# A change to a kernel

A Trainium2 kernel in raw Bass. Each change is traced through the code before it is run; then its result is given, and at the end why.

## The inputs

From the reference program:

~~~python
D_MODEL = 1024
BATCH = 1
SEQ = 256
DEPTH = 4
N_MIXERS = 3
Q_BLOCK = 128
RMS_EPS = 1e-6
SB_HEADS = 16
SB_HEAD_DIM = D_MODEL // SB_HEADS
S5_GROUP = 16
S5_GROUPS = D_MODEL // S5_GROUP
S5_STATE = 64
S5_DT_MIN = 1e-3
S5_DT_MAX = 1e-1
MLA_HEADS = 16
MLA_NOPE = 64
MLA_ROPE = 32
MLA_V = 64
MLA_Q_RANK = 384
MLA_KV_RANK = 256
ROPE_THETA = 10000.0
D_FF = 2816
N_EXPERTS = 8
TOP_K = 2
D_FF_EXPERT = 1408
N_SB = (DEPTH + 2) // 3
N_S5 = (DEPTH + 1) // 3
N_MLA = DEPTH // 3
N_DENSE = (DEPTH + 1) // 2
N_MOE = DEPTH // 2
kernel_name = 'hybrid_stickbreak_s5_mla_moe_trunk'
~~~

The reference program's inputs, by name, type and shape:

~~~text
x: float32 [1, 256, 1024]
norm_mix: float32 [4, 1024]
norm_ffn: float32 [4, 1024]
final_norm: float32 [1024]
sb_w_qkv: float32 [2, 1024, 3072]
sb_w_o: float32 [2, 1024, 1024]
s5_lambda_re: float32 [1, 64, 64]
s5_lambda_im: float32 [1, 64, 64]
s5_log_dt: float32 [1, 64]
s5_b_re: float32 [1, 64, 64, 16]
s5_b_im: float32 [1, 64, 64, 16]
s5_c_re: float32 [1, 64, 16, 64]
s5_c_im: float32 [1, 64, 16, 64]
s5_d: float32 [1, 1024]
s5_w_glu: float32 [1, 1024, 2048]
mla_w_in: float32 [1, 1024, 672]
mla_q_norm: float32 [1, 384]
mla_w_q_b: float32 [1, 384, 1536]
mla_kv_norm: float32 [1, 256]
mla_w_kv_b: float32 [1, 256, 2048]
mla_w_o: float32 [1, 1024, 1024]
ffn_w_gate_up: float32 [2, 1024, 5632]
ffn_w_down: float32 [2, 2816, 1024]
moe_w_router: float32 [2, 1024, 8]
moe_b_router: float32 [2, 8]
moe_w_gate_up: float32 [2, 8, 1024, 2816]
moe_w_down: float32 [2, 8, 1408, 1024]
~~~

## The kernel

This version passes the check below. Parts that the changes do not touch are left out, as marked.

~~~python
from contextlib import ExitStack
import numpy as np
import concourse.bass as bass
from concourse import mybir
F32 = mybir.dt.float32
F32R = mybir.dt.float32r
U32 = mybir.dt.uint32
I32 = mybir.dt.int32
ALU = mybir.AluOpType
ACT = mybir.ActivationFunctionType
AX = mybir.AxisListType
P = 128
D = 1024
L = 256
TT = L // P
KC = D // P
EPS = 1e-6
HEADS, HD = 16, 64
PAIRS = HEADS // 2
NOPE, ROPE, MV = 64, 32, 64
QR, KVR = 384, 256
QH = NOPE + ROPE
# ... lines 23 to 26 left out
W = 384
SLOT = KC * W
RAW, SPL = 4, 3
NEG = -1.0e30
CAP = P
C_ID, C_POW, C_TRI, C_ONE, C_CAUSAL, C_IOTA, C_LOWER, C_ONES, C_COS, C_SIN, C_SEL = (
# ... lines 33 to 50 left out
    half = ROPE // 2
# ... lines 52 to 75 left out
        both = (w + P) // 2
# ... lines 77 to 90 left out
    base = {}
# ... lines 92 to 103 left out
        base[name] = len(pieces)
    DCOLS = widths(D)
# ... lines 106 to 125 left out
    for half in range(2):
# ... lines 127 to 136 left out
def lay_out_weights(inputs):
    pieces, _ = weight_pieces()
    laid = np.zeros((len(pieces), P, SLOT), np.float32)
    for p0, (name, ix, r0, nr, c0, nc_) in enumerate(pieces):
# ... lines 141 to 143 left out
def hybrid_trunk(nc, consts, gain_cols, w_all, x_in, norm_mix, norm_ffn, final_norm, lam_re_in, lam_im_in,
                 log_dt_in, s5_bc, s5_skip, mla_q_norm, mla_kv_norm, w_router,
                 b_router, moe_w_gate_up, moe_w_down, out):
    pieces, base = weight_pieces()
    DCOLS = widths(D)
    GU_D, GU_E = widths(FF), widths(FE)
    MOE_PIECES = 3 * len(GU_E)
    assert MOE_PIECES % RAW == 0 and MOE_PIECES % SPL == 0
    NP = len(pieces)
    with ExitStack() as ctx:
# ... lines 154 to 156 left out
        def sem(name):
            sems[name] = ctx.enter_context(nc.semaphore(name))
            return sems[name]
        PS = ctx.enter_context(nc.psum_tensor("PS", [P, 8, 512], F32))
        psf = PS[:].rearrange("p b n -> p (b n)")
        raw = [sb(f"raw{i}", [P, SLOT]) for i in range(RAW)]
        whi = [sb(f"whi{i}", [P, SLOT], F32R) for i in range(SPL)]
        wlo = [sb(f"wlo{i}", [P, SLOT], F32R) for i in range(SPL)]
        x = sb("x", [P, TT, D])
        hT_hi = sb("hT_hi", [P, KC, L], F32R)
        hT_lo = sb("hT_lo", [P, KC, L], F32R)
        gain = sb("gain", [P, D])
# ... lines 169 to 177 left out
        ident = cst[:, C_ID:C_ID + P]
# ... lines 179 to 243 left out
        raw_in = [sem(f"raw_in{i}") for i in range(RAW)]
        hi_done = sem("hi_done")
        lo_done = sem("lo_done")
        w_used = sem("w_used")
        x_in_s = [sem(f"x_in{t}") for t in range(TT)]
# ... lines 249 to 255 stand in the diff
        nrm_tp, nrm_hi, nrm_lo = sem("nrm_tp"), sem("nrm_hi"), sem("nrm_lo")
        out_s = sem("out_s")
        m_wr, m_wg, m_hi, m_lo = sem("m_wr"), sem("m_wg"), sem("m_hi"), sem("m_lo")
        CHAIN_V = [0]
        def split3(pe, o, st, mv, start, stop):
            (sh, sl), (mh, mlw) = st, mv
            pe.matmul(o, sh, mlw, start=start, stop=False, skip_group_check=True)
            pe.matmul(o, sl, mh, start=False, stop=False, skip_group_check=True)
            return pe.matmul(o, sh, mh, start=False, stop=stop, skip_group_check=True)
        def wpiece(p, k, w):
            v = [q[p % SPL][:, 0:k * w].rearrange("p (k w) -> p k w", k=k) for q in (whi, wlo)]
            return v[0], v[1]
        def at(pair, *ix):
            return pair[0][ix], pair[1][ix]
        TAB0 = base["s5"] + RAW - 1
        assert KC % RAW == 0
        def table(c):
            return raw[(TAB0 + c) % RAW]
        def table_in(eng, c):
            eng.wait_ge(raw_in[(TAB0 + c) % RAW], 16 * ((TAB0 + c) // RAW + 1))
        def psize(p0):
            return pieces[p0][3] // P * pieces[p0][5]
        def load_piece(sp, p0, de=0):
# ... lines 279 to 285 stand in the diff
            sp.dma_start(raw[p0 % RAW][:, 0:n], src[:, 0:n]).then_inc(raw_in[p0 % RAW], 16)
        def split_hi(act, p0, de=0):
            if p0 >= NP:
                return
            n = psize(p0)
            act.wait_ge(raw_in[p0 % RAW], 16 * (p0 // RAW + 1 + (KC // RAW if p0 >= TAB0 else 0))
                        + 16 * (MOE_PIECES // RAW) * de)
            if p0 >= SPL:
                act.wait_ge(w_used, p0 - SPL + 1 + MOE_PIECES * de)
            act.activation(whi[p0 % SPL][:, 0:n], raw[p0 % RAW][:, 0:n], ACT.Copy).then_inc(hi_done, 1)
        def split_lo(dve, p0, de=0):
# ... lines 297 to 319 stand in the diff
            else:
                g = (norm_mix if n % 2 == 0 else norm_ffn)[n // 2]
            return g.rearrange("(a d) -> a d", a=1).to_broadcast([P, D])
        def sp_program(sp):
            sp.dma_start(cst[:, 0:C_FIRST], consts[:, 0:C_FIRST]).then_inc(cst_in, 16)
# ... lines 325 to 332 stand in the diff
                    s5_taps_load(sp, 0)
                    s5_powers_load(sp, 0)
                if p0 == base["sb0"] + 9 + SPL + RAW:
# ... lines 336 to 339 left out
                for c in range(1, KC):
                    if p0 == base["dense0"] + ND["g", c] + SPL + RAW:
# ... lines 342 to 360 left out
        def moe_loads(sp, m):
            b = base[f"moe{m}"]
            with sp.Fori(0, NE) as e:
                for s in range(MOE_PIECES):
                    load_piece(sp, b + s, e)
        def x_ready(eng, n, t):
            if n == 0:
                eng.wait_ge(x_in_s[t], 16)
            else:
                eng.wait_ge(x_up, TT * (n - 1) + t + 1)
        STAGES = ["sb0", "dense0", "s5", "moe0", "mla", "dense1", "sb1", "moe1"]
        def held_back(n, count):
            return range(base[STAGES[n]] + SPL - count, base[STAGES[n]] + SPL) if 1 <= n < 8 else ()
        WHOLE = {2: 0, 8: 1}
        ROUTED = (3, 7)
# ... lines 376 to 383 stand in the diff
        CHUNK_AT.update({3: ((4, 0), (5, 0), (6, 0), (7, 0), (4, 1), (5, 1), (6, 1), (7, 1)),
                         7: ((6, 0), (7, 0), (4, 0), (1, 0), (0, 0), (2, 0), (3, 0), (5, 0))})
        JUNK, MOST = mo["yg"], 6 * P
        def chunk(n, k):
            bank, half = CHUNK_AT[n][k]
            return PS[:, bank, half * L:half * L + L]
        def gain_of(n, k):
            return gain_t[:, n * KC + k:n * KC + k + 1]
        def turn_x(pe, n, ks):
            for k in ks:
                bank, half = CHUNK_AT[n][k]
                if half:
                    k0 = CHUNK_AT[n].index((bank, 0))
                    if n not in ROUTED:
                        pe.wait_ge(nrm_lo, LO0[n] + k0 + 1)
                    elif k0 % 2:
                        pe.wait_ge(nrm_lo, LO0[n] + k0 // 2 + 1)
                    else:
                        pe.wait_ge(nrm_hi, HI0[n] + k0 // 2 + 1)
                for t in range(TT):
                    i = pe.transpose(PS[:, bank, half * L + t * P:half * L + (t + 1) * P],
                                     x[:, t, k * P:(k + 1) * P], ident)
                i.then_inc(nrm_tp, 1)
# ... lines 407 to 416 left out
        def xT_act(act, n, ks):
            for k in ks:
                act.wait_ge(nrm_tp, TP0[n] + k + 1)
                act.activation(xT[:, k, :], chunk(n, k), ACT.Copy).then_inc(nrm_hi, 1)
        def xT_dve(dve, n, ks):
            for k in ks:
                dve.wait_ge(nrm_tp, TP0[n] + k + 1)
                dve.tensor_copy(xT[:, k, :], chunk(n, k)).then_inc(nrm_lo, 1)
        def rows_hi(act, n, t):
            act.wait_ge(nrm_rs, TT * n + t + 1)
            act.activation(mo["hh"][:, t, :], x[:, t, :], ACT.Copy, scale=stat[:, 2, t:t + 1]).then_inc(m_hi, 1)
        def rows_lo(dve, n, t):
            dve.wait_ge(m_hi, TT * (n // 4) + t + 1)
            dve.scalar_tensor_tensor(out=mo["hl"][:, t, :], in0=x[:, t, :], scalar=stat[:, 2, t:t + 1],
                                     in1=mo["hh"][:, t, :].bitcast(F32), op0=ALU.mult, op1=ALU.subtract).then_inc(m_lo, 1)
        def norm_act(act, n):
# ... lines 433 to 444 left out
            if n not in WHOLE:
                if n == 0:
# ... lines 447 to 455 stand in the diff
                for p0 in held_back(n, 1):
                    split_hi(act, p0)
# ... lines 458 to 463 left out
            for j in range(4):
                act.wait_ge(nrm_tp, TP0[n] + j + 1)
                act.activation(s5m["hTf"][:, 2 * j:2 * j + 2, :].rearrange("p k l -> p (k l)"), PS[:, j, :],
                               ACT.Copy).then_inc(nrm_hi, 1)
# ... lines 468 to 472 left out
        def mean_most(dve, ts):
            CHAIN_V[0] += 1
            dve.tensor_scalar(stat[:, 1, ts], stat[:, 3, ts], 1.0 / D, EPS, ALU.mult, ALU.add).then_inc(chain_v, 1)
            dve.wait_ge(chain_v, CHAIN_V[0])
# ... lines 477 to 482 stand in the diff
                dve.wait_ge(nrm_sq, SQ0[n] + SQS[n])
# ... lines 484 to 496 stand in the diff
                        dve.wait_ge(nrm_rs, TT * n + t + 1)
                        dve.tensor_scalar(RS_DIAG[:, t, :], ident, stat[:, 2, t:t + 1], None, ALU.mult)\
# ... lines 499 to 503 left out
            for t in range(TT):
# ... lines 505 to 507 left out
                dve.scalar_tensor_tensor(out=h[:, t, :], in0=x[:, t, :], scalar=stat[:, 2, t:t + 1],
                                         in1=gain[:], op0=ALU.mult, op1=ALU.mult).then_inc(nrm_h, 1)
# ... lines 510 to 518 left out
        def gain_after_sb(pool, a, n):
            pool.wait_ge(at_q, PAIRS * (a + 1))
            pool.wait_ge(at_k, PAIRS * (a + 1))
            pool.dma_start(gain[:], gain_src(n)).then_inc(gain_in, 16)
        def keep_warm(pe, bank, count):
# ... lines 524 to 540 stand in the diff
                for t in range(TT):
                    x_ready(pe, n, t)
                turn_x(pe, n, range(KC))
                return
            keep_warm(pe, WARM_BANK[n], 4)
            for t in range(TT):
                pe.wait_ge(nrm_h, TT * WHOLE[n] + t + 1)
                for k in range(KC):
                    o = (k % 2) * L + t * P
                    i = pe.transpose(PS[:, k // 2, o:o + P], h[:, t, k * P:(k + 1) * P], ident)
                    if t == TT - 1 and k % 2:
                        i.then_inc(nrm_tp, 1)
            keep_warm(pe, 7, 2)
        def hT_ready(pe, n, k=KC - 1):
            pe.wait_ge(nrm_lo, LO0[n] + k + 1)
        def late_turns(pe, n):
            for t in range(TT):
                x_ready(pe, n, t)
            turn_x(pe, n, range(KC))
        def proj_pe(pe, b0, ready, n):
            for i, (c0, w) in enumerate(DCOLS):
# ... lines 562 to 585 stand in the diff
                    p = b0 + i
                    if t == 0:
                        piece_ready(pe, p)
                    wp = wpiece(p, KC, w)
                    for k in range(KC):
# ... lines 591 to 597 stand in the diff
                    last.then_inc(w_used if t else p_half, 1)
        def routed_proj_dve(dve, b0):
            def add(i, t):
                c0, w = DCOLS[i]
                return dve.tensor_tensor(x[:, t, c0:c0 + w], x[:, t, c0:c0 + w], PS[:, 2 * i + t, 0:w], ALU.add)
            for i in range(len(DCOLS)):
# ... lines 604 to 612 left out
            add(1, 1).then_inc(x_most, 1)
# ... lines 614 to 617 left out
            add(2, 1).then_inc(x_up, 1)
        def routed_proj_act(act, b0):
# ... lines 620 to 626 stand in the diff
                split_hi(act, b0 + i + SPL)
        at_q, at_k, at_va, at_vd = sem("at_q"), sem("at_k"), sem("at_va"), sem("at_vd")
# ... lines 629 to 636 left out
        QKW = [w // P for _, w in DCOLS]
# ... lines 638 to 642 left out
        RS_DIAG, RS_ROW = att["az0"][:, :, 0:P], gain[:, 0:L]
        def first_columns(pe, p, norm):
            wp = wpiece(p, KC, W)
            def part(c, ks):
                for k in ks:
                    last = split3(pe, qk_bank(0, c), at(wp, slice(None), k, slice(c * P, (c + 1) * P)),
# ... lines 649 to 670 stand in the diff
            for t in range(TT):
                pe.wait_ge(rs_diag, 2 * (norm // 6) + t + 1)
                last = pe.matmul(PS[:, 0, t * P:(t + 1) * P], ones, RS_DIAG[:, t, :], start=(t == 0), stop=(t == TT - 1),
                                 skip_group_check=True)
            last.then_inc(rs_bc, 1)
        def sb_pe(pe, a, n):
            b0 = base[f"sb{a}"]
            norm = n
            for s in range(2):
                for i, (c0, w) in enumerate(DCOLS):
                    p = b0 + 3 * s + i
                    wp = wpiece(p, KC, w)
# ... lines 683 to 687 left out
                    if n in (2, 3, 4):
                        pe.wait_ge(at_q, NB * a + sum(QKW[:n - 1]))
                    elif n == 5:
                        pe.wait_ge(at_k, NB * a + QKW[0])
# ... lines 692 to 696 left out
            def v_columns(i):
# ... lines 698 to 700 left out
                wp = wpiece(p, KC, w)
# ... lines 702 to 714 left out
            def scores(i):
# ... lines 716 to 723 left out
                for j in range(2):
                    r = slice(j * HD, (j + 1) * HD)
                    z = PS[:, ZB[i % 3] + j, :]
                    pe.matmul(z[:, 0:L], KT[r, i, 0:P], QT[r, i, 0:L], start=True, stop=False,
                              skip_group_check=True)
                    last = pe.matmul(z[:, L:L + P], KT[r, i, P:L], QT[r, i, P:L], start=False, stop=False,
                                     skip_group_check=True)
                last.then_inc(at_z, 1)
            def tails(i):
                pe.wait_ge(at_m, PAIRS * a + i + 1)
                sp = SP_[i % 2]
                for j in range(2):
# ... lines 736 to 738 left out
                    last = pe.matmul(z[:, L:L + P], negtri, sp[:, j, L:L + P], start=False, stop=True,
                                     skip_group_check=True)
                last.then_inc(at_c, 1)
            def values(i):
# ... lines 743 to 748 left out
                for j in range(2):
# ... lines 750 to 753 left out
                    last = pe.matmul(o[:, P:L], VV[:, 1, c], w[:, j, L:L + P], start=False, stop=True,
                                     skip_group_check=True)
# ... lines 756 to 769 left out
            ready = lambda k: pe.wait_ge(at_ol, PAIRS * a + k + 1)
# ... lines 771 to 774 left out
        def sb_act(act, a, n):
# ... lines 776 to 804 left out
            for i in range(1, PAIRS + 2):
# ... lines 806 to 818 left out
                if i >= 2:
                    k = i - 2
                    act.wait_ge(at_pv, PAIRS * a + k + 1)
                    act.activation(hT_hi[:, k, :], PS[:, 6 + k % 2, 0:L], ACT.Copy).then_inc(at_oh, 1)
# ... lines 823 to 826 left out
        def sb_dve(dve, a, n):
            b0 = base[f"sb{a}"]
            def link(ins):
                CHAIN_V[0] += 1
                ins.then_inc(chain_v, 1)
                dve.wait_ge(chain_v, CHAIN_V[0])
# ... lines 833 to 870 left out
            for i in range(2, PAIRS + 2):
# ... lines 872 to 875 left out
                dve.tensor_tensor(hT_lo[:, k, :], PS[:, 6 + k % 2, 0:L], hT_hi[:, k, :].bitcast(F32),
                                  ALU.subtract).then_inc(at_ol, 1)
                if i == PAIRS:
                    split_lo(dve, b0 + 8 + SPL)
                if a == 0:
# ... lines 881 to 887 stand in the diff
            def strict(t):
                for j in range(2):
                    v = t[:, j, :].rearrange("p (c q) -> p c q", q=P)[:, 0:3:2, :]
                    last = pool.affine_select(out=v, in_=v, compare_op=ALU.is_gt, fill=0.0, base=0,
# ... lines 892 to 906 left out
        ND, NX = numbered(JD), numbered(len(GU_E))
        def turn_at(j):
            return (4 if j == 1 else 2) * 512
        def dense_pe(pe, f, n):
            b0 = base[f"dense{f}"]
            def gate_or_up(kind, j):
                p, w = b0 + ND[kind, j], GU_D[j][1]
                piece_ready(pe, p)
                wp = wpiece(p, KC, w)
                bank = 0 if kind == "g" else 2
                by_chunk = kind == "g" and j == 0
                for t, k in [(t, k) for k in range(KC) for t in range(TT)] if by_chunk else \
# ... lines 919 to 925 stand in the diff
                                  at(wp, slice(None), k, slice(None)), k == 0, k == KC - 1)
                last.then_inc(w_used, 1)
            def last_down(i, half):
                p, kc = b0 + ND["d", i], GU_D[i][1] // P
                if half == 0:
                    piece_ready(pe, p)
                    pe.wait_ge(f_lo, JD * f + i + 1)
                wp = wpiece(p, kc, D)
                for t in range(TT):
                    for c in range(kc):
                        s = slice(c * L + t * P, c * L + (t + 1) * P)
                        last = split3(pe, PS[:, 4 + 2 * t + half, :], (AHI[i % 2][:, s], ALO[i % 2][:, s]),
# ... lines 938 to 943 left out
            for j in range(JD + 2):
# ... lines 945 to 962 left out
                elif 2 <= j:
# ... lines 964 to 967 left out
                    wp = wpiece(p, kc, D)
# ... lines 969 to 1005 left out
        def dense_dve(dve, f, n):
            b0 = base[f"dense{f}"]
            def low_part(j):
                m = GU_D[j][1] // P * L
                dve.wait_ge(f_hi, JD * f + j + 1)
                dve.tensor_tensor(ALO[j % 2][:, 0:m], psf[:, turn_at(j + 1):turn_at(j + 1) + m],
                                  AHI[j % 2][:, 0:m].bitcast(F32), ALU.subtract).then_inc(f_lo, 1)
            for j in range(JD):
# ... lines 1014 to 1018 left out
                if f == 0 and j >= 1:
                    s5_powers_dve(dve, j)
# ... lines 1021 to 1024 left out
                dve.wait_ge(f_silu, JD * f + j + 1)
                for t in range(TT):
                    i = dve.scalar_tensor_tensor(out=ff["act"][:, t, 0:w], in0=PS[:, 2 + t, 0:w],
# ... lines 1028 to 1033 stand in the diff
            split_lo(dve, b0 + ND["u", JD - 1] + SPL)
            if f == 0:
                s5_taps_dve(dve, JD - 1)
# ... lines 1037 to 1073 left out
        def glink(pool, ins):
            RG[0] += 1
            ins.then_inc(chain_g, 1)
# ... lines 1077 to 1150 left out
        def s5_turns_dve(dve, part):
# ... lines 1152 to 1156 left out
            def link(ins):
                k[0] += 1
                ins.then_inc(chain_v, 1)
                dve.wait_ge(chain_v, k[0])
# ... lines 1161 to 1263 left out
        def s5_powers_dve(dve, c):
            k = [CHAIN_V[0]]
            def link(ins):
                k[0] += 1
                ins.then_inc(chain_v, 1)
                dve.wait_ge(chain_v, k[0])
            o, pa = ff["g_out"][:, T_G].rearrange("p (r q i o) -> p r q i o", r=4, q=2, i=5), ff["t_pow"]
            cn_ = ff["t_bt"][:, 256:512].rearrange("p (r q o) -> p r q o", r=4, q=2)
            tmp = ff["g_tmp"][:].rearrange("p (r i o) -> p r i o", r=4, i=4)
            if c == 0:
                dve.wait_ge(s5_pa, 1)
            else:
                dve.wait_ge(s5_gw, 16 * c)
            dve.wait_ge(s5_gd, c + (c == 0))
            dve.wait_ge(s5_cn, 16 * (c + 1))
            shape = [P, 4, 4, 32]
            cr, ci = (cn_[:, :, q, :].rearrange("p r (a o) -> p r a o", a=1).to_broadcast(shape) for q in range(2))
            pr, pi = (pa[:, 4 * c:4 * c + 4, q, :].rearrange("p r (i a) -> p r i a", a=1).to_broadcast(shape)
                      for q in range(2))
            dve.tensor_copy(o[:, :, :, 0, :], cn_)
            dve.tensor_tensor(o[:, :, 0, 1:5, :], cr, pr, ALU.mult)
            link(dve.tensor_tensor(tmp, ci, pi, ALU.mult))
            dve.tensor_tensor(o[:, :, 1, 1:5, :], cr, pi, ALU.mult)
            link(dve.tensor_tensor(o[:, :, 0, 1:5, :], o[:, :, 0, 1:5, :], tmp, ALU.subtract))
            link(dve.tensor_tensor(tmp, ci, pr, ALU.mult))
            dve.tensor_tensor(o[:, :, 1, 1:5, :], o[:, :, 1, 1:5, :], tmp, ALU.add).then_inc(s5_gp, 1)
            CHAIN_V[0] = k[0]
        def s5_taps_dve(dve, c):
            k = [CHAIN_V[0]]
            def link(ins):
                k[0] += 1
                ins.then_inc(chain_v, 1)
                dve.wait_ge(chain_v, k[0])
# ... lines 1297 to 1310 left out
            dve.tensor_tensor(o[:, :, 1], o[:, :, 1], tmp, ALU.subtract).then_inc(s5_gd, 1)
        def s5_pe(pe):
            hTf, xx, kb = s5m["hTf"], s5m["xx"], s5m["kb"]
            by4 = lambda a: a.rearrange("p (k i) -> p k i", i=4)
            def inputs(c):
                table_in(pe, c)
                if c == 0:
                    pe.wait_ge(nrm_hi, HI0[2] + 4)
# ... lines 1319 to 1328 left out
            def kernels(c):
# ... lines 1330 to 1332 left out
                for q in range(2):
                    for r in range(4):
                        last = pe.matmul(PS[32 * r:32 * r + 32, 6, 0:P], b[:, r, q, :],
                                         g[:, r, q, 0:4, :].rearrange("p i o -> p (i o)"), start=(q == 0), stop=(q == 1),
                                         skip_group_check=True)
# ... lines 1338 to 1367 left out
            b0 = base["s5"]
            for i, (c0, w) in enumerate(DCOLS):
                for q in range(2):
                    p = b0 + 2 * i + q
                    piece_ready(pe, p)
                    if i == 2 and q == 0:
                        pe.wait_ge(s5_pr, 1)
# ... lines 1375 to 1381 stand in the diff
                                pe.wait_ge(s5_yl, k + 1)
                            last = split3(pe, PS[:, 4 * (i % 2) + 2 * q + t, 0:w],
                                          at((hT_hi, hT_lo), slice(None), k, slice(t * P, (t + 1) * P)),
                                          at(wp, slice(None), k, slice(None)), k == 0, k == KC - 1)
# ... lines 1386 to 1388 left out
        def s5_act(act):
# ... lines 1390 to 1393 left out
            for i in range(KC + 2):
                if i >= 2:
# ... lines 1396 to 1402 left out
                    act.activation(hT_hi[:, k, :], s5m["yt"][:, k % 2, :], ACT.Copy).then_inc(s5_yh, 1)
                if i < KC:
                    if i >= 2:
                        act.wait_ge(s5_cv, i - 1)
                    act.activation(s5m["dd"][:, i % 2, :], ident, ACT.Copy, scale=dT[:, i:i + 1]).then_inc(s5_dd, 1)
                    act.wait_ge(s5_k, i + 1)
                    for r in range(4):
                        v = slice(32 * r, 32 * r + 32)
                        last = act.activation(s5m["kb"][v, i % 2, :, v], PS[v, 6, 0:P].rearrange("p (d o) -> p d o", d=4),
                                              ACT.Copy)
                    last.then_inc(s5_ke, 1)
# ... lines 1414 to 1420 stand in the diff
                if i >= 1:
                    act.wait_ge(s5_pr, i)
# ... lines 1423 to 1434 left out
        def s5_dve(dve):
            vk = [CHAIN_V[0]]
            def mark(ins):
                vk[0] += 1
                ins.then_inc(chain_v, 1)
# ... lines 1440 to 1448 left out
            for c in range(KC):
# ... lines 1450 to 1460 left out
                for q, ready in enumerate((n, n2)):
                    dve.wait_ge(chain_v, ready)
                    z = mark(dve.tensor_tensor_scan(zz[:, q, :], d, vv[:, q, :], 0.0, ALU.mult, ALU.add))
                for q in range(2):
                    dve.wait_ge(chain_v, z - 1 + q)
# ... lines 1466 to 1469 left out
                dve.wait_ge(chain_v, n)
                now, then = slice(1, 64), slice(0, 63)
                dve.tensor_tensor(xx[:, c % 2, 0, :, now], k3(pp[:, 0, 0, :])[:, :, then], k3(pp[:, 1, 1, :])[:, :, then], ALU.add)
                dve.tensor_tensor(xx[:, c % 2, 1, :, now], k3(pp[:, 1, 0, :])[:, :, then], k3(pp[:, 0, 1, :])[:, :, then],
                                  ALU.subtract).then_inc(s5_x, 1)
# ... lines 1475 to 1478 left out
            def link(ins):
                dve.wait_ge(chain_v, mark(ins))
            b0 = base["s5"]
            for i, (c0, w) in enumerate(DCOLS):
# ... lines 1483 to 1489 left out
                dve.wait_ge(s5_pr, i + 1)
                for t in range(TT):
# ... lines 1492 to 1498 stand in the diff
            CHAIN_V[0] = vk[0]
            dve.wait_ge(nrm_sq, SQ0[3] + 2)
# ... lines 1501 to 1533 left out
        def s5_loads(sp):
            for c in range(KC):
                sp.wait_ge(s5_tw[c % 2], 16 * (c // 2 + 1))
# ... lines 1537 to 1543 stand in the diff
        m_ge, m_ovf = sem("m_ge"), sem("m_ovf")
        m_pe, m_dve = sem("m_pe"), sem("m_dve")
# ... lines 1546 to 1576 left out
        def moe_pe(pe, m, n):
# ... lines 1578 to 1583 left out
            for k in range(KC):
                if k % 2:
                    pe.wait_ge(nrm_lo, LO0[n] + k // 2 + 1)
                else:
                    pe.wait_ge(nrm_hi, HI0[n] + k // 2 + 1)
                r = slice(32 * (k % 4), 32 * (k % 4) + 32)
                last = pe.matmul(PS[r, 1, 0:L], wr[:, k, :], xT[:, k, :], start=(k < 4), stop=(k >= 4),
                                 skip_group_check=True)
# ... lines 1592 to 1600 left out
            pe.matmul(PS[:, 2, 0:2 * NE], lower, sel[:].rearrange("p t e -> p (t e)"), start=True, stop=False,
                      skip_group_check=True)
# ... lines 1603 to 1607 left out
            def gather(e, banks, up_read=None):
# ... lines 1609 to 1612 left out
                for k in range(KC):
# ... lines 1614 to 1616 left out
                    for t in range(TT):
                        mv = mo["pick"][:, t].rearrange("p i s -> p (i s)")
                        pe.matmul(o, mo["hh"][:, t, k * P:(k + 1) * P], mv, start=(t == 0), stop=False, skip_group_check=True)
                        last = pe.matmul(o, mo["hl"][:, t, k * P:(k + 1) * P], mv, start=False, stop=(t == TT - 1),
                                         skip_group_check=True)
                    if k % 2:
                        last.then_inc(ex.gr, 1)
            def scatter():
                for q, bank in enumerate((1, 6, 7, 4)):
# ... lines 1626 to 1628 left out
                    pe.matmul(PS[:, bank, :], mo["put"][:, t, :], mo["ylo"][:, c], start=True, stop=False,
                              skip_group_check=True)
                    pe.matmul(PS[:, bank, :], mo["put"][:, t, :], mo["yhi"][:, c], start=False, stop=True,
                              skip_group_check=True).then_inc(ex.sc, 1)
            def expert(e, first, last_e, par):
                g = NE * m + e
                def gate_or_up(kind, j):
                    p, de = moe_split(m, e, NX[kind, j])
                    w = GU_E[j][1]
                    piece_ready(pe, p, de)
                    wp = wpiece(p, KC, w)
# ... lines 1640 to 1653 left out
                def down(j, between=None):
                    p, de = moe_split(m, e, NX["d", j])
# ... lines 1656 to 1663 left out
                    wp = wpiece(p, kc, D)
# ... lines 1665 to 2084 left out
        HG = HEADS // 2
# ... lines 2086 to 2225 left out
        def mla_act(act):
# ... lines 2227 to 2242 left out
            for i in range(2):
# ... lines 2244 to 2257 left out
                for j in range(0, 4, 2):
                    act.wait_ge(l_qt, 4 * i + j + 1)
                    act.activation(qTm[:, HG * i + 2 * j:HG * i + 2 * j + 2, :],
                                   PS[0:QH, 4 + j, :].rearrange("p (a l) -> p a l", a=2), ACT.Copy).then_inc(l_qe, 1)
            for i in range(HEADS + 5):
                if i < HEADS:
# ... lines 2264 to 2267 left out
                    for t, (c, w) in enumerate(((0, P), (P, L))):
                        ins = act.activation(pb[:, c:c + w], PS[:, i % 3, c:c + w], ACT.Exp,
                                             bias=ml["nm"][:, i % 4, t:t + 1], scale=MLA_SCALE,
                                             accum_out=ml["sm"][:, i, t:t + 1])
                    ins.then_inc(l_p, 1)
# ... lines 2273 to 2281 left out
        def mla_dve(dve):
# ... lines 2283 to 2285 left out
            def link(ins):
                k[0] += 1
                ins.then_inc(chain_v, 1)
                dve.wait_ge(chain_v, k[0])
# ... lines 2290 to 2370 left out
            def out_lo(g):
                dve.wait_ge(l_oh, g + 1)
                dve.tensor_tensor(hT_lo[:, 2 * g:2 * g + 2, :].rearrange("p k l -> p (k l)"), PS[:, 3, :],
                                  hT_hi[:, 2 * g:2 * g + 2, :].rearrange("p k l -> p (k l)").bitcast(F32),
                                  ALU.subtract).then_inc(l_ol, 1)
# ... lines 2376 to 2388 left out
                if i >= 8 and i % 4 == 0:
                    out_lo(i // 4 - 2)
# ... lines 2391 to 2403 stand in the diff
            s5_setup_act(act)
            s5_setup_act2(act)
# ... lines 2406 to 2418 left out
            norm_act(act, 7)
            moe_act(act, 1, 7)
# ... lines 2421 to 2426 stand in the diff
            sb_dve(dve, 0, 0)
            norm_dve(dve, 1)
# ... lines 2429 to 2443 left out
        def _(pool):
# ... lines 2445 to 2471 left out
        def _(pe):
# ... lines 2473 to 2504 left out
~~~

## The check

Each version is built for the chip and then run in the instruction-level simulator with its race detector on. The run must end, and the outputs must be finite and agree with the reference within bounds. A version can fail by a data race, a semaphore race, a deadlock, NaN or inf, wrong values, a read of memory that it has not written, or a refusal by the build. The simulator fills memory that was never written with NaN and refuses most reads of bytes that still belong to an earlier tile.

## Change 1, to the kernel above

~~~diff
--- before.py
+++ after.py
@@ -249,7 +249,9 @@
         cst_in, cst2_in, cols_in = sem("cst_in"), sem("cst2_in"), sem("cols_in")
         gain_in = sem("gain_in")
         x_up, x_most, p_half = sem("x_up"), sem("x_most"), sem("p_half")
-        first_hi, first_lo = sem("first_hi"), sem("first_lo")
+        MORE = 3
+        first_in = [sem(f"first_in{i}") for i in range(MORE)]
+        p_chunk = sem("p_chunk")
         rs_diag, rs_bc = sem("rs_diag"), sem("rs_bc")
         chain_v, chain_g = sem("chain_v"), sem("chain_g")
         nrm_sq, nrm_ms, nrm_rs, nrm_h = sem("nrm_sq"), sem("nrm_ms"), sem("nrm_rs"), sem("nrm_h")
@@ -279,7 +281,7 @@
             if TAB0 <= p0 < base["moe0"]:
                 sp.wait_ge(s5_o, p0 + 1 - TAB0 + KC - RAW)
             elif p0 >= RAW:
-                sp.wait_ge(lo_done, p0 - RAW + 1 + MOE_PIECES * de)
+                sp.wait_ge(lo_done, p0 - RAW + 1 + MORE + MOE_PIECES * de)
             n = psize(p0)
             src = w_all[p0] if type(de) is int else \
                 w_all[bass.ds(p0 + MOE_PIECES * de, 1)].rearrange("a p n -> (a p) n")
@@ -297,23 +299,21 @@
             if p0 >= NP:
                 return
             n = psize(p0)
-            dve.wait_ge(hi_done, p0 + 1 + MOE_PIECES * de)
+            dve.wait_ge(hi_done, p0 + 1 + MORE + MOE_PIECES * de)
             dve.tensor_tensor(wlo[p0 % SPL][:, 0:n], raw[p0 % RAW][:, 0:n],
                               whi[p0 % SPL][:, 0:n].bitcast(F32), ALU.subtract).then_inc(lo_done, 1)
-        FIRST = psize(0) // 2
-        def split_first_hi(act):
-            act.wait_ge(raw_in[0], 16)
-            act.activation(whi[0][:, 0:FIRST], raw[0][:, 0:FIRST], ACT.Copy).then_inc(first_hi, 1)
-            act.activation(whi[0][:, FIRST:2 * FIRST], raw[0][:, FIRST:2 * FIRST], ACT.Copy).then_inc(hi_done, 1)
-        def split_first_lo(dve):
-            dve.wait_ge(first_hi, 1)
-            dve.tensor_tensor(wlo[0][:, 0:FIRST], raw[0][:, 0:FIRST], whi[0][:, 0:FIRST].bitcast(F32), ALU.subtract)\
-                .then_inc(first_lo, 1)
-            dve.wait_ge(hi_done, 1)
-            dve.tensor_tensor(wlo[0][:, FIRST:2 * FIRST], raw[0][:, FIRST:2 * FIRST],
-                              whi[0][:, FIRST:2 * FIRST].bitcast(F32), ALU.subtract).then_inc(lo_done, 1)
+        FIRST = psize(0) // (MORE + 1)
+        def first_part(i):
+            return slice(i * FIRST, (i + 1) * FIRST)
+        def split_first_hi(act, i):
+            act.wait_ge(first_in[i] if i < MORE else raw_in[0], 16)
+            act.activation(whi[0][:, first_part(i)], raw[0][:, first_part(i)], ACT.Copy).then_inc(hi_done, 1)
+        def split_first_lo(dve, i):
+            dve.wait_ge(hi_done, i + 1)
+            dve.tensor_tensor(wlo[0][:, first_part(i)], raw[0][:, first_part(i)],
+                              whi[0][:, first_part(i)].bitcast(F32), ALU.subtract).then_inc(lo_done, 1)
         def piece_ready(pe, p0, de=0):
-            pe.wait_ge(lo_done, p0 + 1 + MOE_PIECES * de)
+            pe.wait_ge(lo_done, p0 + 1 + MORE + MOE_PIECES * de)
         def gain_src(n):
             if n == 8:
                 g = final_norm
@@ -325,8 +325,12 @@
             for t in range(TT):
                 sp.dma_start(x[:, t, :], x_in[0].rearrange("(t p) d -> t p d", p=P)[t]).then_inc(x_in_s[t], 16)
             sp.dma_start(gain_t[:], gain_cols).then_inc(cols_in, 16)
+            for i in range(MORE + 1):
+                sp.dma_start(raw[0][:, first_part(i)], w_all[0][:, first_part(i)])\
+                    .then_inc(first_in[i] if i < MORE else raw_in[0], 16)
             for p0 in range(base["s5"] + RAW - 1):
-                load_piece(sp, p0)
+                if p0:
+                    load_piece(sp, p0)
                 if p0 == RAW - 1:
                     sp.dma_start(cst[:, C_FIRST:C_END], consts[:, C_FIRST:C_END]).then_inc(cst2_in, 16)
                 if p0 == base["sb0"] + 7 + SPL + RAW:
@@ -376,8 +380,9 @@
         TURNS, HIS, LOS, SQS = ([8, 8, 4, 8, 8, 8, 8, 8], [8, 8, 4, 4, 8, 8, 8, 4], [8, 8, 0, 4, 8, 8, 8, 4],
                                 [2, 2, 2, 4, 2, 2, 2, 3, 2])
         TP0, HI0, LO0, SQ0 = ([sum(c[:n]) for n in range(9)] for c in (TURNS, HIS, LOS, SQS))
-        AFTER_PROJ = ((6, 0), (7, 0), (2, 0), (3, 0), (4, 0), (5, 0), (6, 1), (7, 1))
-        CHUNK_AT = {0: ((0, 0), (1, 0), (2, 0), (3, 0), (7, 0), (4, 0), (5, 0), (6, 0)),
+        AFTER_PROJ = ((6, 0), (7, 0), (0, 0), (1, 0), (2, 0), (3, 0), (6, 1), (7, 1))
+        IN_PROJ = 6
+        CHUNK_AT = {0: tuple((k // 2, k % 2) for k in range(KC)),
                     1: AFTER_PROJ, 5: AFTER_PROJ,
                     4: ((4, 0), (5, 0), (6, 0), (7, 0), (2, 0), (3, 0), (4, 1), (5, 1)),
                     6: ((0, 0), (1, 0), (2, 0), (3, 0), (0, 1), (1, 1), (2, 1), (3, 1))}
@@ -447,9 +452,11 @@
                     act.wait_ge(cols_in, 16)
                 for k in range(KC):
                     act.wait_ge(nrm_tp, TP0[n] + k + 1)
+                    if n in (1, 5) and k < IN_PROJ:
+                        act.wait_ge(p_chunk, IN_PROJ * (n // 4) + k + 1)
                     act.activation(hT_hi[:, k, :], chunk(n, k), ACT.Copy, scale=gain_of(n, k)).then_inc(nrm_hi, 1)
-                if n == 0:
-                    split_first_hi(act)
+                    if n == 0 and k % 2:
+                        split_first_hi(act, k // 2)
                 if n == 6:
                     split_hi(act, base["sb1"] + 1)
                 rows_sq(act, n)
@@ -477,6 +484,10 @@
         def mean_last(dve, t):
             dve.scalar_tensor_tensor(out=stat[:, 1, t:t + 1], in0=stat[:, 0, t:t + 1], scalar=1.0 / D,
                                      in1=stat[:, 1, t:t + 1], op0=ALU.mult, op1=ALU.add).then_inc(nrm_ms, 1)
+        def norm_low(dve, n, k):
+            dve.wait_ge(nrm_hi, HI0[n] + k + 1)
+            dve.scalar_tensor_tensor(out=hT_lo[:, k, :], in0=chunk(n, k), scalar=gain_of(n, k),
+                                     in1=hT_hi[:, k, :].bitcast(F32), op0=ALU.mult, op1=ALU.subtract).then_inc(nrm_lo, 1)
         def norm_dve(dve, n):
             if n in ROUTED:
                 xT_dve(dve, n, (5, 7) if n == 3 else (7,))
@@ -484,13 +495,10 @@
                 mean_last(dve, 1)
                 return
             if n not in WHOLE:
-                for k in range(KC):
-                    dve.wait_ge(nrm_hi, HI0[n] + k + 1)
-                    dve.scalar_tensor_tensor(out=hT_lo[:, k, :], in0=chunk(n, k), scalar=gain_of(n, k),
-                                             in1=hT_hi[:, k, :].bitcast(F32), op0=ALU.mult, op1=ALU.subtract)\
-                        .then_inc(nrm_lo, 1)
-                if n == 0:
-                    split_first_lo(dve)
+                for k in range(IN_PROJ if n in (1, 5) else 0, KC):
+                    norm_low(dve, n, k)
+                    if n == 0 and k % 2:
+                        split_first_lo(dve, k // 2)
                 mean_sq(dve, n)
                 if n in (0, 6):
                     for t in range(TT):
@@ -524,17 +532,23 @@
             for _ in range(count):
                 pe.matmul(PS[:, bank, :], ident, cst[:, C_IOTA:C_IOTA + 512], start=True, stop=True,
                           skip_group_check=True)
+        WARM_FIRST = 8
+        wr_f = gain[:, 512:768]
         WARM_BANK = (None, 7, 0, 4, 0, 7, 0, 7, None)
         def norm_pe(pe, n):
             if n == 0:
+                pe.wait_ge(chain_v, 1)
+                for _ in range(WARM_FIRST):
+                    pe.matmul(PS[:, 7, 0:P], wr_f[:, 0:P], wr_f[:, 0:P], start=True, stop=True, skip_group_check=True)
                 pe.wait_ge(cst_in, 16)
                 for t in range(TT):
                     pe.wait_ge(x_in_s[t], 16)
                     for k in range(KC):
-                        bank = CHUNK_AT[0][k][0]
-                        i = pe.transpose(PS[:, bank, t * P:(t + 1) * P], x[:, t, k * P:(k + 1) * P], ident)
-                        if t == TT - 1:
-                            i.then_inc(nrm_tp, 1)
+                        bank, half = CHUNK_AT[0][k]
+                        o = half * L + t * P
+                        i = pe.transpose(PS[:, bank, o:o + P], x[:, t, k * P:(k + 1) * P], ident)
+                        if t == TT - 1 and k % 2:
+                            i.then_inc(nrm_tp, 2)
                 return
             if n == 4:
                 keep_warm(pe, WARM_BANK[n], 1)
@@ -562,24 +576,33 @@
                 p = b0 + i
                 piece_ready(pe, p)
                 wp = wpiece(p, KC, w)
-                for t in range(TT):
-                    for k in range(KC):
-                        if i == 0 and t == 0:
-                            ready(k)
-                        last = split3(pe, PS[:, 2 * i + t, 0:w], at((hT_hi, hT_lo), slice(None), k, slice(t * P, (t + 1) * P)),
-                                      at(wp, slice(None), k, slice(None)), k == 0, k == KC - 1)
+                by_chunk = i == len(DCOLS) - 1
+                for t, k in [(t, k) for k in range(KC) for t in range(TT)] if by_chunk else \
+                        [(t, k) for t in range(TT) for k in range(KC)]:
+                    if i == 0 and t == 0:
+                        ready(k)
+                    if by_chunk and (t, k) == (0, 2):
+                        pe.wait_ge(x_most, 2 * (n // 4) + 1)
+                        turn_x(pe, n, range(IN_PROJ))
+                    last = split3(pe, PS[:, 2 * i + t, 0:w], at((hT_hi, hT_lo), slice(None), k, slice(t * P, (t + 1) * P)),
+                                  at(wp, slice(None), k, slice(None)), k == 0, k == KC - 1)
+                    if by_chunk and t == TT - 1 and k < IN_PROJ:
+                        last.then_inc(p_chunk, 1)
                 last.then_inc(w_used, 1)
-        def proj_dve(dve, b0, between=None):
+        def proj_dve(dve, b0, n):
             for i, (c0, w) in enumerate(DCOLS):
+                if i == len(DCOLS) - 1:
+                    for k in range(IN_PROJ):
+                        norm_low(dve, n, k)
                 dve.wait_ge(w_used, b0 + i + 1)
                 for t in range(TT):
                     ins = dve.tensor_tensor(x[:, t, c0:c0 + w], x[:, t, c0:c0 + w], PS[:, 2 * i + t, 0:w], ALU.add)
                     if i == len(DCOLS) - 1:
                         ins.then_inc(x_up, 1)
+                if i == len(DCOLS) - 2:
+                    ins.then_inc(x_most, 1)
                 if i < len(DCOLS) - 2:
                     split_lo(dve, b0 + i + SPL)
-                    if between:
-                        between()
         def routed_proj_pe(pe, b0, ready):
             for t in range(TT):
                 for i, (c0, w) in enumerate(DCOLS):
@@ -591,7 +614,7 @@
                         if i == 0 and t == 0:
                             ready(k)
                         if t == 1 and i == len(DCOLS) - 1 and k == KC // 2:
-                            pe.wait_ge(x_most, 2)
+                            pe.wait_ge(x_most, 4)
                             turn_x(pe, 7, range(6))
                         last = split3(pe, PS[:, 2 * i + t, 0:w], at((hT_hi, hT_lo), slice(None), k, slice(t * P, (t + 1) * P)),
                                       at(wp, slice(None), k, slice(None)), k == 0, k == KC - 1)
@@ -620,7 +643,7 @@
             sq_last(act, 7, 0, 0)
             rows_hi(act, 7, 0)
             split_hi(act, b0 + SPL)
-            act.wait_ge(x_most, 2)
+            act.wait_ge(x_most, 4)
             sq_most(act, 7, 1)
         def proj_act(act, b0):
             for i in range(len(DCOLS) - 1):
@@ -649,22 +672,25 @@
                                   at((hT_hi, hT_lo), slice(None), k, slice(None)), k == 0, k == KC - 1)
                 return last
             if norm == 0:
-                hT_ready(pe, norm)
-                pe.wait_ge(first_lo, 1)
-                for c in range(QKW[0]):
-                    part(c, range(4))
-                piece_ready(pe, p)
+                for k in range(KC):
+                    hT_ready(pe, norm, k)
+                    if k == KC - 2:
+                        piece_ready(pe, p)
+                    elif k % 2 == 0:
+                        pe.wait_ge(lo_done, k // 2 + 1)
+                    for c in range(QKW[0]):
+                        last = part(c, (k,))
             else:
                 piece_ready(pe, p)
                 late_turns(pe, norm)
                 hT_ready(pe, norm, 3)
                 for c in range(QKW[0]):
                     part(c, range(4))
-            for c in range(QKW[0]):
-                for k in range(4, KC):
-                    if c == 0:
-                        hT_ready(pe, norm, k)
-                    last = part(c, (k,))
+                for c in range(QKW[0]):
+                    for k in range(4, KC):
+                        if c == 0:
+                            hT_ready(pe, norm, k)
+                        last = part(c, (k,))
             last.then_inc(w_used, 1)
             if norm == 0:
                 pe.wait_ge(cst2_in, 16)
@@ -881,7 +907,7 @@
                     s5_turns_dve(dve, k)
             if a == 0:
                 s5_taps_dve(dve, 0)
-                proj_dve(dve, b0 + 9, lambda: s5_powers_dve(dve, 0))
+                proj_dve(dve, b0 + 9, n + 1)
             else:
                 routed_proj_dve(dve, b0 + 9)
         def sb_pool(pool, a, n):
@@ -919,7 +945,11 @@
                         [(t, k) for t in range(TT) for k in range(KC)]:
                     if by_chunk and t == 0:
                         if k == 0:
-                            late_turns(pe, n)
+                            hT_ready(pe, n, 3)
+                        if k == 2:
+                            for r in range(TT):
+                                x_ready(pe, n, r)
+                            turn_x(pe, n, range(IN_PROJ, KC))
                         hT_ready(pe, n, k)
                     last = split3(pe, PS[:, bank + t, 0:w],
                                   at((hT_hi, hT_lo), slice(None), k, slice(t * P, (t + 1) * P)),
@@ -1028,6 +1058,8 @@
                                                  scalar=stat[:, 2, t:t + 1], in1=ff["sg"][:, t, 0:w],
                                                  op0=ALU.mult, op1=ALU.mult)
                 i.then_inc(f_mul, 1)
+                if f == 0 and j == 0:
+                    s5_powers_dve(dve, 0)
                 if j < JD - 1:
                     split_lo(dve, p + SPL)
             low_part(JD - 1)
@@ -1375,7 +1407,7 @@
                     wp = wpiece(p, KC, w)
                     for t in range(TT):
                         if i == 2 and q == 1 and t == 1:
-                            pe.wait_ge(x_most, 1)
+                            pe.wait_ge(x_most, 2)
                             turn_x(pe, 3, range(4))
                         for k in range(KC):
                             if i == 0 and q == 0 and t == 0:
@@ -1414,7 +1446,7 @@
             b0 = base["s5"]
             for i, (c0, w) in enumerate(DCOLS):
                 if i == 2:
-                    act.wait_ge(x_most, 1)
+                    act.wait_ge(x_most, 2)
                     for t in range(TT):
                         sq_most(act, 3, t)
                 split_hi(act, b0 + 2 * i + SPL)
@@ -1492,7 +1524,7 @@
                     ins = dve.tensor_tensor(x[:, t, c0:c0 + w], x[:, t, c0:c0 + w], s5g["prod"][:, t, 0:w], ALU.add)
                 if i == 1:
                     ins.then_inc(x_most, 1)
-                    dve.wait_ge(x_most, 1)
+                    dve.wait_ge(x_most, 2)
                 else:
                     link(ins)
                 split_lo(dve, b0 + 2 * i + 1 + SPL)
@@ -1537,7 +1569,7 @@
                 sp.wait_ge(s5_gw, 16 * (c + 1))
                 sp.wait_ge(s5_ww, 16 * (c + 1))
                 if c < RAW:
-                    sp.wait_ge(lo_done, base["s5"] + c)
+                    sp.wait_ge(lo_done, base["s5"] + c + MORE)
                 else:
                     sp.wait_ge(s5_o, c - RAW + 1)
                 sp.dma_start(table(c)[:], tabs[c]).then_inc(raw_in[(TAB0 + c) % RAW], 16)
@@ -2391,13 +2423,14 @@
             out_lo(3)
             split_lo(dve, b0 + 5 + SPL)
             CHAIN_V[0] = k[0]
-            proj_dve(dve, b0 + 6)
+            proj_dve(dve, b0 + 6, 5)
         block = ctx.enter_context(nc.Block())
         @block.sync
         def _(sp):
             sp_program(sp)
         @block.scalar
         def _(act):
+            act.preload_act_table_set("natural_log_exp_and_others")
             norm_act(act, 0)
             for p0 in range(1, SPL):
                 split_hi(act, p0)
@@ -2421,6 +2454,8 @@
             norm_act(act, 8)
         @block.vector
         def _(dve):
+            CHAIN_V[0] += 1
+            dve.memset(wr_f, 0.5).then_inc(chain_v, 1)
             norm_dve(dve, 0)
             for p0 in range(1, SPL):
                 split_lo(dve, p0)
~~~

### Trace

1. Inventory of the hunks.
- Semaphores: `first_hi`/`first_lo` go; `first_in[0..2]` and `p_chunk` come.
- `load_piece`, `split_lo`, `piece_ready` and `s5_loads` add `MORE`=3.
- Piece 0 is loaded, split high and split low in four parts of `raw[0]`, `whi[0]`, `wlo[0]`.
- `AFTER_PROJ` moves to banks 6,7,0,1,2,3,6,7; `CHUNK_AT[0]` packs two chunks per bank in banks 0-3.
- `norm_act`/`norm_dve`: `p_chunk` wait, new `norm_low`.
- `norm_pe(0)`: warm matmuls on `wr_f` into bank 7; `nrm_tp` rises by 2.
- `proj_pe`/`proj_dve`: six turns inside the last piece. `x_most` thresholds shift by the new increments.
- `first_columns` goes chunk by chunk; `dense_pe` turns only chunks 6,7; `s5_powers_dve(0)` moves into dense j=0.
- An activation table preload and a memset of `wr_f` are added.

2. Piece 0 counts. `psize(0)` is 8·384=3072 if the first width is 384 (`W`), so `FIRST`=768, exactly two k chunks. Parts 0-2 raise `first_in[i]` to 16 and part 3 raises `raw_in[0]` to 16. `hi_done` and `lo_done` each reach 4 for piece 0. Piece p then ends at p+4, which is `p0 + 1 + MORE`. Piece 4 reloads `raw[0]` after `lo_done` 4, all four parts read. Table c=0 waits `base["s5"] + c + MORE`, matching. Hidden waits on these counters, if any, are left out.

3. Can the first columns outrun the splits? PE at k=0 waits `hT_ready(0)` and `lo_done` 1 (chunks 0,1); at k=2, 2; at k=4, 3; at k=6, `piece_ready` = 4. ACT does chunks 0,1 and then part 0; DVE follows in the same order. No cycle.

4. Which bank does `qk_bank(0,c)` name? Its definition is left out. In norm 6, `part(c, range(4))` runs after `hT_ready(3)` while chunks 4-7 still sit in banks 0-3. The target banks of a passing kernel are thus outside 0-3, and the new chunks of norm 0 sit in 0-3 as well. Interleaving k outside c: groups were already interleaved at k=4, each with `k == 0` as start, so sharing one bank would already have cleared bits.

5. `norm_pe(0)`: t=0 writes all eight halves, t=1 raises `nrm_tp` by 2 at odd k. Both halves of a bank are written before ACT reads it, so PE never writes a bank under a reader. ACT at k=0 waits 1 and gets 2. An increment of 2 departs from the Trainium skill's overview, which gives compute semaphores increments of 1; no printed line shows the builder accepting or refusing it. Totals remain 8.

6. Does packing leave ACT and DVE on one bank? ACT at k=1 reads bank 0 half 1 after `nrm_tp`; DVE at k=0 reads bank 0 half 0 after `nrm_hi` 1. Nothing orders these two reads. The Trainium skill's PSUM page says two engines reading one bank and quadrant collide on silicon, reads against reads included. The check is the simulator's race detector; two reads carry no data dependence. Whether it counts them is not shown. This remains the main open point.

7. Warm matmuls. `wr_f` is `gain[:, 512:768]`, F32 in SBUF; DVE memsets it and raises `chain_v` to 1, PE waits 1. The counter `CHAIN_V[0]` is raised first, so later DVE waits shift with it. `RS_ROW` is `gain[:, 0:L]`, disjoint. The Pool load into `gain` waits `at_q` and `at_k`, later than these PE matmuls. Bank 7 has no reader then. Another early user of those columns would be in omitted lines.

8. `proj_pe`, last piece (banks 4,5). At (0,2) PE waits `x_most` and turns chunks 0-5 into banks 6,7,0,1,2,3. Banks 0-3 were read by the adds of i=0,1, and `x_most` sits on the last of these. Widths 384+384 cover columns 0-767, six chunks. The open groups are in banks 4,5, untouched by the turns. In sb0, banks 6,7 were last read before `at_ol` of every pair, awaited by `ready(k)`. For mla the corresponding bank readers are partly omitted.

9. `x_most` history: sb0 gives 1, s5 2, mla 3, sb1 4. Waits: n=1 → 1, s5 → 2, n=5 → 3, routed → 4. All agree. The value of n passed to `proj_pe` is in an omitted call line.

10. Overwrite of `hT_hi[:, k]` while the projection reads it? ACT waits `p_chunk` 0+k+1 (n=1) or 6+k+1 (n=5), raised on t=1 of chunk k in the last piece. For k=6,7 the turn itself comes after the whole projection on PE. DVE writes `hT_lo` only after `nrm_hi`. Ordered.

11. Deadlock around `norm_low` in `proj_dve`? DVE needs ACT, which needs PE's turns and `p_chunk`; PE needs only `x_most`, already raised. Then `w_used`, the last adds and `x_up`. Dense waits `nrm_lo` for its norm's first four chunks at k=0, `x_up` at k=2, turns 6,7, and ACT and DVE finish. Dense piece 0 was split in iteration 0 of `proj_dve`. Acyclic, provided the omitted head of `norm_act` does not wait `x_up`.

12. Dense gate writes banks 0,1, where chunks 2,3 lie. `hT_ready(pe, n, 3)` comes before the first matmul, closing it. Up writes banks 2,3 after all eight are ready. The half-1 turns in 6,7 wait `nrm_lo` for the matching half 0. `rows_sq` follows chunk 7, whose turn followed both `x_up` increments.

13. `s5_powers_dve(0)` now follows `f_mul` of j=0. It needs `s5_gd` 1, already given in sb0, and precedes powers 1 at j=1. If SP waits for its result near piece sb0+16, dense pieces 0 and 1 are already loaded, so j=0 still runs. No cycle appears.

14. Preload: the set name matches the table set holding exp and ln. The call's existence is not shown.

15. Weighing. All counters and bank reuses traced agree. The riskiest access is the new half-bank pair in norm 0: PE against readers is closed by the increment at odd k, while ACT read against DVE read of one bank stays open, dangerous on silicon and possibly invisible to a detector of conflicting accesses. The increment by 2 is a smaller risk. The forecast is a pass, with a bank-conflict race as the leading alternative.

Verdict before the run: it passes the check (chance of passing: 70 in 100).

### Result

The version failed with a data race.

~~~text
PsumBankConflict: PSUM bank conflict (core 0): DVE READ(PS) and the earlier Activation READ(PS) both use PSUM bank 0, partitions 0-31, and nothing orders them: the earlier instruction is Activation instruction #2 and engine DVE is only synchronized with Activation instructions through #1.
Prior Instruction I-590 : ACT Activation wait:S[nrm_tp]>=2 out=[dt.float32r@hT_hi_set+256:[[2048, 128], [1, 256]]] in=[dt.float32@PS_set+256:[[4096, 128], [1, 256]], 0, dt.float32@gain_t_set+1:[[64, 128], [1, 1]], 0] func=ActivationFunctionType.Copy  update:S[nrm_hi]++1
Current Instruction I-2602 : DVE TensorScalarPtr wait:S[nrm_hi]>=1 out=[dt.float32r@hT_lo_set:[[2048, 128], [1, 256]]] in=[dt.float32@PS_set:[[4096, 128], [1, 256]], dt.float32@gain_t_set:[[64, 128], [1, 1]], dt.float32@hT_hi_set:[[2048, 128], [1, 256]]] op0=AluOpType.mult reverse0=False op1=AluOpType.subtract reverse1=False apply_transpose=False is_tensor_scalar_addr=False is_scalar_tensor_tensor=True is_tensor_tensor_scan=False negate_second_output=False  update:S[nrm_lo]++1
~~~

## Trying a fix

Step 6 found this: I-590 is `norm_act` reading chunk 1 in bank 0, I-2602 is `norm_low` reading chunk 0. Chunk pairs 2/3, 4/5 and 6/7 share the slip. At odd `k`, ACT must await the preceding chunk's `nrm_lo`; moving chunks could meet `qk_bank`.

~~~diff
--- before.py
+++ after.py
@@ -455,4 +455,6 @@
                     if n in (1, 5) and k < IN_PROJ:
                         act.wait_ge(p_chunk, IN_PROJ * (n // 4) + k + 1)
+                    if n == 0 and k % 2:
+                        act.wait_ge(nrm_lo, LO0[n] + k)
                     act.activation(hT_hi[:, k, :], chunk(n, k), ACT.Copy, scale=gain_of(n, k)).then_inc(nrm_hi, 1)
                     if n == 0 and k % 2:
~~~

At odd `k` ACT starts only after DVE has read the other half of the bank; DVE's own read of chunk `k` already follows `nrm_hi`. DVE needs only earlier ACT work, including the preceding `hi_done`, so no cycle arises. No count changes. The remaining risk is a later fault hidden by this one: the reused banks in `proj_pe`, the moved `s5_powers_dve`, or left-out waits on shifted counters. A pass is favored. Chance of passing: 80 in 100.

The patched version passed the check.

The pass confirms the cause and shows no later fault in this check; the patched version was not run on a chip. The patch cures: at odd `k` Activation waits until DVE has read the bank's other half. It gives up the overlap of those two reads, which share a bank; from `k = 3` on, Activation also waits for the `split_first_lo` that stands before that read on DVE. `norm_low`'s wait is another place where they could be ordered. That moving chunks could meet `qk_bank` rests on a left-out definition.

## Why change 1 failed

The deciding rule is in the message and on the Trainium skill's PSUM page: two engines on one bank and quadrant need an order, reads against reads included, even where the columns are disjoint. Before the change each chunk of norm 0 had its own bank, so the same wait for `HI0[n] + k + 1`, then written in `norm_dve`, was enough.

On a chip (not run) the unrepaired order can raise `PSUM_COLLISION` and return wrong data, as that page reports from measurement.

The trace in hindsight. Step 6 found the exact pair, then left it open: "Whether it counts them is not shown." That was true of the printed check, which names a data race but does not say whether two reads of one bank count. The PSUM page, cited in the same step, does count two reads, and the message shows that the simulator does too. The step gave weight to the missing data dependence, which does not matter for a bank conflict. Step 15 carried this on as "possibly invisible to a detector of conflicting accesses" and forecast a pass over a fault already traced to its lines.

In norm 6, where halves were already shared, `turn_x` waits on `nrm_lo` before writing half 1, which puts DVE's read of half 0 before Activation's read of half 1. Norm 0 in the failing version has no such wait.

The smaller doubt, `then_inc(nrm_tp, 2)`, also stands in the patched version, so it was no fault for this check.

To carry over. When a change packs two PSUM chunks into one bank, check that every two accesses by different engines (TensorE, Activation, DVE) to one quadrant of that bank are ordered, reads against reads included, even when their columns are disjoint.
